# A change to a kernel

A Trainium2 kernel in raw Bass. Each change is traced through the code before it is run; then its result is given, and at the end why.

## The inputs

From the reference program:

~~~python
D_MODEL = 1024
BATCH = 1
SEQ = 1024
DEPTH = 2
CHUNK = 64
N_META = 16
N_A_LAYERS = DEPTH // 2
N_B_LAYERS = DEPTH - N_A_LAYERS
GDN_HEADS = 8
GDN_HEAD_DIM = 128
GDN_WIDTH = GDN_HEADS * GDN_HEAD_DIM
CONV_WIDTH = 4
SB_HEADS = 16
SB_HEAD_DIM = 64
SB_WIDTH = SB_HEADS * SB_HEAD_DIM
SB_BLOCK = 128
D_FF = -(-(8 * D_MODEL) // (3 * 256)) * 256
GDN_IN_COLS = 4 * GDN_WIDTH + 2 * GDN_HEADS
EPS = 1e-6
kernel_name = "yoco_gdn_stickbreaking_hybrid"
_drawn_inputs = setup_inputs
def setup_inputs(seed: int = 0) -> dict:
    key = jax.random.key(seed)
    ks = jax.random.split(key, 20)
    f32 = jnp.float32
    dense = lambda k, shape, fan_in: jax.random.normal(k, shape, f32) * (fan_in ** -0.5)
    gain = lambda k, shape: 1.0 + 0.02 * jax.random.normal(k, shape, f32)
    dt = jnp.exp(jax.random.uniform(ks[5], (N_A_LAYERS, GDN_HEADS), f32, math.log(1e-3), math.log(1e-1)))
    return {
        "x": jax.random.normal(ks[0], (BATCH, SEQ, D_MODEL), f32),
        "meta_tokens": jax.random.normal(ks[1], (N_META, D_MODEL), f32),
        "gdn_norm_g": gain(ks[2], (N_A_LAYERS, D_MODEL)),
        "gdn_w_in": dense(ks[3], (N_A_LAYERS, D_MODEL, GDN_IN_COLS), D_MODEL),
        "gdn_conv_w": dense(ks[4], (N_A_LAYERS, CONV_WIDTH, 3 * GDN_WIDTH), CONV_WIDTH),
        "gdn_a_log": jnp.log(jax.random.uniform(ks[6], (N_A_LAYERS, GDN_HEADS), f32, 1.0, 16.0)),
        "gdn_dt_bias": dt + jnp.log(-jnp.expm1(-dt)),
        "gdn_onorm_g": gain(ks[7], (N_A_LAYERS, GDN_HEAD_DIM)),
        "gdn_w_out": dense(ks[8], (N_A_LAYERS, GDN_WIDTH, D_MODEL), GDN_WIDTH),
        "kv_norm_g": gain(ks[9], (D_MODEL,)),
        "w_kv": dense(ks[10], (D_MODEL, 2 * SB_WIDTH), D_MODEL),
        "sb_norm_g": gain(ks[11], (N_B_LAYERS, D_MODEL)),
        "sb_w_q": dense(ks[12], (N_B_LAYERS, D_MODEL, SB_WIDTH), D_MODEL),
        "sb_w_o": dense(ks[13], (N_B_LAYERS, SB_WIDTH, D_MODEL), SB_WIDTH),
        "ffn_norm_g": gain(ks[14], (DEPTH, D_MODEL)),
        "ffn_w_gate_up": dense(ks[15], (DEPTH, D_MODEL, 2 * D_FF), D_MODEL),
        "ffn_w_down": dense(ks[16], (DEPTH, D_FF, D_MODEL), D_FF),
        "final_norm_g": gain(ks[17], (D_MODEL,)),
    }
def setup_inputs(seed=0):
    import zlib
    import numpy as np
    out = dict(_drawn_inputs(seed))
    spreads = {}
    factors = {'gdn_onorm_g': 4.438,
     'kv_norm_g': 5.395,
     'sb_norm_g': 8.0,
     'ffn_norm_g': 3.021,
     'final_norm_g': 2.872}
    for name, (base, spread) in spreads.items():
        noise = np.random.default_rng([zlib.crc32(name.encode()), seed]).standard_normal(out[name].shape)
        drawn = base * np.exp(spread * noise) if base else spread * noise
        out[name] = __import__('jax').numpy.asarray(drawn.astype(out[name].dtype))
    for name, factor in factors.items():
        out[name] = (out[name] * factor).astype(out[name].dtype)
    return out
~~~

## The kernel

This version passes the check below. Parts that the changes do not touch are left out, as marked.

~~~python
import concourse.bass as bass
from concourse import mybir
from contextlib import ExitStack
F32 = mybir.dt.float32
F32R = mybir.dt.float32r
BF16 = mybir.dt.bfloat16
ALU = mybir.AluOpType
ACT = mybir.ActivationFunctionType
D = 1024
KT = D // 128
SEQ = 1024
META = 16
L = SEQ + META
# ... lines 14 to 21 left out
BELOW = [(2, 4, 26, 2), (4, 8, 13, 4), (8, 16, 6, 8), (16, 32, 3, 16), (32, 40, 2, 32)]
# ... lines 23 to 27 left out
PAIRS = 8
ALL_CH = [(0, 348), (348, 346), (694, 346)]
SEQ_CH = [(META, 512), (META + 512, 512)]
# ... lines 31 to 33 left out
    def __init__(self, jobs, ring, chunks, prev, mm_jobs=None):
        self.jobs, self.ring, self.chunks, self.nch = jobs, ring, chunks, len(chunks)
# ... lines 36 to 41 left out
P_IN = Phase(32, 4, ALL_CH, None)
P_GO = Phase(8, 4, ALL_CH, P_IN)
P_F0 = Phase(6 * FG, 6, ALL_CH, P_GO, 4 * FG)
P_KV = Phase(16, 4, ALL_CH, P_F0)
P_Q = Phase(8, 4, SEQ_CH, P_KV)
P_O = Phase(8, 4, SEQ_CH, P_Q)
P_F1 = Phase(6 * FG, 6, SEQ_CH, P_O, 4 * FG)
TAKEN0 = {P_IN: 6, P_GO: 102, P_KV: 126, P_Q: 174, P_O: 190}
# ... lines 50 to 56 left out
UNITS = [(h, i) for big in (7, 6, 5, 4) for h in range(2) for i in (big, 7 - big)]
NU = len(UNITS)
# ... lines 59 to 76 left out
TURN_NO = turn_numbers()
def last_turn(U):
    return TURN_NO["P", U, len(TURNS[UNITS[U % NU][1]]) - 1]
def z_place(U):
    u = U % NU
    n = META + 128 * (UNITS[u][1] + 1)
    return (0 if u % 2 == 0 else 2048 - max(n, 512)), n
def down_banks(nch):
    return list(range(2 * nch, 8)) + list(range(nch, 2 * nch))
def trunk(nc, x, meta_tokens, gdn_norm_g, gdn_w_in, gdn_conv_w, gdn_a_log, gdn_dt_bias, gdn_onorm_g,
          gdn_w_out, kv_norm_g, w_kv, sb_norm_g, sb_w_q, sb_w_o, ffn_norm_g, ffn_w_gate_up,
# ... lines 88 to 96 stand in the diff
    w_kvv = w_kv.rearrange("(k p) n -> p k n", p=128)
    w_q = sb_w_q[0].rearrange("(k p) n -> p k n", p=128)
    w_o = sb_w_o[0].rearrange("(k p) n -> p k n", p=128)
    w_gu = [ffn_w_gate_up[i].rearrange("(k p) n -> p k n", p=128) for i in range(2)]
    w_dn = [ffn_w_down[i].rearrange("(t p) n -> t p n", p=128) for i in range(2)]
    ctx = ExitStack()
    with ctx:
        def sem(name):
            return ctx.enter_context(nc.semaphore(name))
        def keep(name, shape, dt=F32):
            return ctx.enter_context(nc.sbuf_tensor(name, shape, dt))
# ... lines 108 to 115 left out
        with ExitStack() as a:
            def over_x(name, shape, dt=F32):
                return a.enter_context(nc.sbuf_tensor(name, shape, dt))
# ... lines 119 to 123 left out
            with ExitStack() as b:
                b.enter_context(nc.sbuf_tensor("xpad", [128, KT, L], F32))
                obuf = b.enter_context(nc.sbuf_tensor("obuf", [128, 2, L], F32))
# ... lines 127 to 139 left out
            gact = over_x("gact", [128, L])
            aact = over_x("aact", [128, L])
            AH = over_x("AH", [128, 2, L], F32R)
            AL = over_x("AL", [128, 2, L], F32R)
            with ExitStack() as b:
                sqb = b.enter_context(nc.sbuf_tensor("sqb", [128, 2, KT, 348], F32))
            with ExitStack() as b:
                gB = b.enter_context(nc.sbuf_tensor("gB", [128, D], F32))
                fo = b.enter_context(nc.sbuf_tensor("fo", [128, 4, D], F32))
                fsq = b.enter_context(nc.sbuf_tensor("fsq", [128, 8], F32))
        with ExitStack() as a:
# ... lines 151 to 171 stand in the diff
            Xqk = head_only("Xqk", [128, 16, C])
            Xv = head_only("Xv", [128, 8, C])
            gBc = head_only("gBc", [128, 8, C])
# ... lines 175 to 178 left out
            onx = head_only("onx", [128, KT, L])
        XH = keep("XH", [128, KT, L], F32R)
        XL = keep("XL", [128, KT, L], F32R)
        with ExitStack() as a:
# ... lines 183 to 185 left out
        with ExitStack() as a:
            def gdn_const(name, shape, dt=F32):
                return a.enter_context(nc.sbuf_tensor(name, shape, dt))
# ... lines 189 to 194 left out
            wabH = gdn_const("wabH", [128, KT, 16], F32R)
            wabL = gdn_const("wabL", [128, KT, 16], F32R)
        with ExitStack() as a:
# ... lines 198 to 212 stand in the diff
            att("tpad", [128, 288])
            set_o = key_query("o")
            dvT1 = att("dvT1", [128, L])
            dV12 = [att(f"dV{i}", [128, 9, 256]) for i in range(2)]
            PB[1] = att("PB1", [128, 1152])
            Psm[1] = att("PS1", [128, 640])
            PTb[1] = att("PTb1", [128, 1056])
            PTs = [att(f"PTs{i}", [128, 544]) for i in range(2)]
        gpad = keep("gpad", [128, 2 * L + 512])
        with ExitStack() as a:
            def core(name, shape, dt=F32):
                return a.enter_context(nc.sbuf_tensor(name, shape, dt))
# ... lines 225 to 227 left out
            NT, Kde, V, U, attn, Qd, Kd = ([None, None] for _ in range(7))
# ... lines 229 to 262 left out
        raw_in = [sem(f"raw_in{s}") for s in range(6)]
        w_gain, w_hi, w_lo, mm_chunk, taken, d_mm, d_add = (sem(n) for n in (
            "w_gain", "w_hi", "w_lo", "mm_chunk", "taken", "d_mm", "d_add"))
        y_hi, y_lo, sq_r, acc_r, ss_r, ssln, r_r = (sem(n) for n in (
            "y_hi", "y_lo", "sq_r", "acc_r", "ss_r", "ssln", "r_r"))
        c_dt = sem("c_dt")
        x_in = [sem(f"x_in{i}") for i in range(3)]
        p_in, cst, cst2, x_tr, x_cpa, x_cpv, p_cp = (sem(n) for n in (
            "p_in", "cst", "cst2", "x_tr", "x_cpa", "x_cpv", "p_cp"))
        ab_in, ab_h, ab_l, ab_mm, ab_cp, sml = (sem(n) for n in (
            "ab_in", "ab_h", "ab_l", "ab_mm", "ab_cp", "sml"))
        conv = sem("conv")
        ob = sem("ob")
        stored = [sem("stored0"), sem("stored1")]
        gate_r, silu_g, gate_2, act_a, act_h, act_l = (sem(n) for n in (
            "gate_r", "silu_g", "gate_2", "act_a", "act_h", "act_l"))
        o_out = [sem(f"o_out{i}") for i in range(4)]
# ... lines 280 to 286 left out
        for n in ("ss kk tr x xu ft ks up op sp oss rn eg dec vt xc mh ml oc orn dm kn nt att u kd r us snew on "
                  "sq m0 lt qk sm2").split():
            cs[n] = [sem(f"c_{n}{g}") for g in range(2)]
        c_load, c_loadv, c_gb, c_gs, c_gate, c_s0, x_hi, x_lo = (sem(n) for n in (
# ... lines 291 to 301 left out
                return t[..., 0:96].rearrange(("p (m w) -> p m w" if len(t.shape) == 2 else "p h (m w) -> p h m w"), w=32)[..., 0:3:2, :]
            return t[..., 0:2 * b * count].rearrange(("p (m w) -> p m w" if len(t.shape) == 2 else "p h (m w) -> p h m w"),
                                                     w=2 * b)[..., 0:b]
# ... lines 305 to 316 stand in the diff
            return dV12[j % 2] if j else dV0
        def P_of(U):
            return (PB, Psm)[U % 2][U // 2 % 2]
# ... lines 320 to 325 left out
        def weights_of(ph, j):
            w = {P_GO: w_go, P_KV: w_kvv, P_Q: w_q, P_O: w_o}[ph]
# ... lines 328 to 330 left out
        TILES = [(0, META, 8)] + [(META + 128 * t, 128, t) for t in range(8)]
# ... lines 332 to 338 left out
        def _(sp):
# ... lines 340 to 349 left out
            sp.dma_start(xin[0:META, 8, :], meta_tokens).then_inc(x_in[0], 16)
# ... lines 351 to 358 left out
            sp.dma_start(alog[:, :], gdn_a_log[0:1, :].broadcast_to([C, 8])).then_inc(c_dt, 16)
            sp.dma_start(dtb[:, :], gdn_dt_bias[0:1, :].broadcast_to([C, 8])).then_inc(c_dt, 16)
            for j in range(4, 4 * GH):
# ... lines 362 to 366 left out
                if j == 30:
                    for b in range(2):
                        sp.wait_ge(stored[b], 8 * QKV)
# ... lines 370 to 372 left out
                    sp.dma_start(gBc[:, :, :], s_g[0:1].broadcast_to([128, 8, C])).then_inc(c_gb, 16)
            for b in range(2):
                sp.wait_ge(stored[b], 16 * 16)
# ... lines 376 to 381 left out
            for c in range(1, NC):
# ... lines 383 to 390 left out
                for g in range(2):
                    sp.wait_ge(cs["tr"][g], c)
# ... lines 393 to 396 left out
            for g in range(2):
                sp.wait_ge(cs["up"][g], NC - 1)
                sp.wait_ge(cs["r"][g], NC - 1)
                sp.wait_ge(cs["att"][g], NC)
# ... lines 401 to 408 left out
            def gate_up(ph, layer, s, col):
                sp.dma_start(slot3(raw[s]), w_gu[layer][:, :, ds(col, 128)]).then_inc(raw_in[s], 16)
            def down_rows(layer, s, row):
                sp.dma_start(raw[s][:, :], w_dn[layer][ds(row, 1)].rearrange("a p n -> p (a n)")).then_inc(raw_in[s], 16)
            def ffn(ph, layer, before):
                nch, DU = ph.nch, 8 * ph.nch
                d0 = 24 * FG * layer
                for s, col in ((0, 0), (1, FF), (2, 128), (3, FF + 128)):
                    sp.wait_ge(mm_chunk, before.mm0 + before.nch * (before.jobs - 3 + s))
# ... lines 418 to 442 left out
            for l in range(4, P_GO.jobs):
# ... lines 444 to 447 left out
            weight(P_KV, 0)
            for l in range(1, 4):
                sp.wait_ge(mm_chunk, P_KV.mm0 - 3 * (3 - l))
                weight(P_KV, l)
            plain(P_KV, 4)
            for l in range(4):
# ... lines 454 to 481 stand in the diff
            sp.wait_ge(t_z, NU * (PAIRS - 1))
            for l in range(4):
                weight(P_O, l)
            plain(P_O, 4)
            ffn(P_F1, 1, P_O)
            sp.dma_start(gB[:, :], final_norm_g.rearrange("(a n) -> a n", a=1).broadcast_to([128, D])).then_inc(c_dt, 16)
            for t in range(QB):
                sp.wait_ge(x_cpv, 9 + t + 1)
                sp.dma_start(out[0, t * 128:(t + 1) * 128, :], fo[:, t % 4, :]).then_inc(o_out[t % 4], 16)
# ... lines 491 to 497 stand in the diff
            pool.memset(ident[:, :], 0.0).then_inc(cst, 1)
            pool.memset(negm[:, :], 0.0).then_inc(cst, 1)
# ... lines 500 to 535 left out
            for i, (t0, n, _) in enumerate(TILES):
# ... lines 537 to 540 left out
                pool.tensor_tensor(sqx[:, i % 2, :, 0:n], hT[:, :, t0:t0 + n], hT[:, :, t0:t0 + n], ALU.mult).then_inc(sq_r, 1)
            def squares(h, g):
# ... lines 543 to 546 left out
                pool.tensor_tensor(sq[g][:, :, :].rearrange("p w (h j) -> p w h j", h=HG), src, src,
                                   ALU.mult).then_inc(cs["sq"][g], 1)
            for j, (h, s) in enumerate(IN_JOBS):
                pool.wait_ge(ob, j + 1)
                pool.dma_start(s_in_w[h + s * 8:h + s * 8 + 1].rearrange("t p c j -> p (t c) j"),
                               obuf[:, j % 2, :].rearrange("p (c j) -> p c j", j=C)).then_inc(stored[j % 2], 16)
# ... lines 553 to 562 left out
            def mask(c, k, g):
# ... lines 564 to 568 left out
                if v < 5:
                    n = WIDTH[v]
                    lt = by_head(LT[g][:, 256 * v:256 * v + 256])[:, :, 0:n]
                    _, _, count, width = BELOW[v]
# ... lines 573 to 584 left out
            def decayed(h, g, w):
# ... lines 586 to 590 left out
                pool.tensor_tensor(by_head(dst[:, :]), KQ[g][:, :, w, :], by_head(EG[g][:, :]), ALU.mult).then_inc(cs["qk"][g], 1)
            def fade(t, g):
# ... lines 593 to 598 left out
                pool.tensor_tensor(by_head(S[g][:, :]), by_head(S[g][:, :]),
                                   egl[:, t % 3, HG * g:HG * g + HG].unsqueeze(2).broadcast_to([128, HG, 128]),
                                   ALU.mult).then_inc(cs["sm2"][g], 1)
            for c in range(-1, NC):
                levels, t, h = c >= 0, c - 1, c + 1
                head = h < NC
# ... lines 605 to 640 left out
            def ffn(ph, layer):
# ... lines 642 to 644 left out
                with pool.Fori(0, FG) as g:
                    for t in range(2):
                        for ch, (t0, n) in enumerate(chs):
                            o = slice(t0 - t00, t0 - t00 + n)
                            pool.wait_ge(silu_g, g * (2 * nch) + (a0 + nch * t + ch + 1))
                            pool.tensor_tensor(gact[:, o], gact[:, o], rs[:, t0:t0 + n], ALU.mult).then_inc(gate_2, 1)
            accumulate(P_GO)
            ffn(P_F0, 0)
            for ch, (t0, n) in enumerate(ALL_CH):
# ... lines 654 to 692 stand in the diff
                pool.memset(PTs[h][:, 512:544], 0.0).then_inc(t_zero, 1)
# ... lines 694 to 713 stand in the diff
        def _(act):
            def hi(s, count):
                act.wait_ge(raw_in[s], count)
                act.activation(WH[s][:, :], raw[s][:, :], ACT.Copy).then_inc(w_hi, 1)
            def hi_scaled(s, count):
                act.wait_ge(w_gain, count)
                act.activation(WH[s][:, :], raw[s][:, :], ACT.Copy).then_inc(w_hi, 1)
            def rsqrt(dst, sums, i):
                act.wait_ge(ss_r, i + 1)
                act.activation(dst, sums, ACT.Ln, bias=epsc[:, 0:1], scale=1.0 / D).then_inc(ssln, 1)
# ... lines 724 to 727 left out
            for i, (t0, n, _) in enumerate(TILES):
                act.wait_ge(x_tr, 2 * i + 3)
                act.activation(hT[:, 0:4, t0:t0 + n], PS[:, 2 * (i % 3), :].rearrange("p (k n) -> p k n", k=4)[:, :, 0:n],
                               ACT.Copy).then_inc(x_cpa, 1)
                act.wait_ge(x_cpa, i + 1)
                act.wait_ge(x_cpv, i + 1)
                act.activation(YH[:, :, t0:t0 + n], hT[:, :, t0:t0 + n], ACT.Copy).then_inc(y_hi, 1)
                if i:
                    u0, un, _ = TILES[i - 1]
# ... lines 737 to 743 left out
            act.activation(wabH[:, :, :], wab[:, :, :], ACT.Copy).then_inc(ab_h, 1)
            hi_scaled(2, 3)
            hi_scaled(3, 4)
            def in_job(j):
# ... lines 748 to 750 left out
                else:
                    act.wait_ge(taken, TAKEN0[P_IN] + 3 * (j + 1))
                if j > 1:
                    act.wait_ge(stored[b], 16 * (j // 2))
                act.activation(obuf[:, b, :], cac[:, :], ACT.Silu).then_inc(ob, 1)
                if j + 4 < len(IN_JOBS):
                    hi_scaled(j % 4, j + 5)
            def norms(h, g):
# ... lines 759 to 762 left out
                act.activation(rr[:, :, :], PS[:, b0:b0 + 2, 0:GW], ACT.Ln, bias=epsc[:, 0:1]).then_inc(cs["rn"][g], 1)
# ... lines 764 to 773 left out
            act.activation(t80[1][:, :, :], t80[1][:, :, :], ACT.Ln, bias=epsc[0:C, 1:2]).then_inc(sml, 1)
# ... lines 775 to 816 left out
            def result(t, g):
                act.wait_ge(cs["op"][g], t + 1)
                if t:
                    act.wait_ge(cs["oss"][g], t)
                    act.wait_ge(cs["on"][g], 2 * t)
                act.activation(osq[g][:, :], PS[:, 4 + g + 2 * (t == NC - 1), 0:GW], ACT.Square).then_inc(cs["oc"][g], 1)
                act.activation(o[g][:, :], PS[:, 4 + g + 2 * (t == NC - 1), 0:GW], ACT.Copy).then_inc(cs["oc"][g], 1)
# ... lines 824 to 838 left out
            for c in range(-1, NC + 1):
                levels, t, h = 0 <= c < NC, c - 1, c + 1
                tail, head = 0 <= t, h < NC
# ... lines 842 to 881 left out
            def residual(ph, nxt):
# ... lines 883 to 885 left out
                for l in range(ph.jobs):
                    for ch, (t0, n) in enumerate(ph.chunks):
                        act.wait_ge(taken, TAKEN0[ph] + PLACE[ph][l, ch] + 1)
# ... lines 889 to 898 left out
            def ffn(ph, layer):
# ... lines 900 to 910 left out
                def high(g, t):
                    act.wait_ge(act_a, g * (2 * nch) + (a0 + nch * (t + 1)))
                    act.wait_ge(d_mm, g * DU + d0)
                    act.activation(AH[:, t, 0:W], aact[:, 0:W], ACT.Copy).then_inc(act_h, 1)
# ... lines 915 to 936 left out
            hi_scaled(1, 34)
            last_high(FG - 1, 1)
            act.preload_act_table_set(LOG_EXP)
            for ch, (t0, n) in enumerate(ALL_CH):
                act.wait_ge(d_add, 24 * (FG - 1) + 8 * (ch + 1))
                act.activation(YH[:, :, t0:t0 + n], hT[:, :, t0:t0 + n], ACT.Copy).then_inc(y_hi, 1)
# ... lines 943 to 945 left out
                if ch == 1:
                    hi_scaled(2, 35)
# ... lines 948 to 966 stand in the diff
                if U > 3:
                    act.wait_ge(t_tr, last_turn(U - 4) + 1)
                act.activation(P_of(U)[:, 0:n], PSf[:, z0:z0 + n], ACT.Sigmoid, scale=-0.125).then_inc(t_kp, 1)
            def take_turned(U, g):
                k0, nb = TURNS[UNITS[U % NU][1]][g]
                n = TURN_NO["P", U, g]
                act.wait_ge(t_tr, n + 1)
                if U > 3:
                    act.wait_ge(t_pv, U // 4 * 2 - 1 + U % 2)
                if n == last_turn(U):
                    act.wait_ge(t_zero, 6)
                    act.activation(PT_of(U)[0:META, tail_of(U):tail_of(U) + 32], PS[0:META, 4 + n % 2, 128 * nb + 96:128 * nb + 128], ACT.Copy)
                act.activation(PT_of(U)[:, 128 * k0:128 * (k0 + nb)], PS[:, 4 + n % 2, 0:128 * nb], ACT.Copy).then_inc(t_ca, 1)
            def take_values(j, g):
                k0, nb = V_PARTS[g]
                n = TURN_NO["V", j, g]
                rows = META if g == 2 else 128
                act.wait_ge(t_tr, n + 1)
                act.wait_ge(t_zero, 2 if j == 0 else 10)
                if j > 2:
                    act.wait_ge(t_pv, NU // 2 * (j - 1))
# ... lines 988 to 999 stand in the diff
                take_turned(unit, 0)
                if unit + 3 < PAIRS * NU:
                    kept(unit + 3)
                for g in range(1, parts):
                    take_turned(unit, g)
# ... lines 1005 to 1018 stand in the diff
            result(0)
            residual(P_O, P_F1)
            last_high = ffn(P_F1, 1)
            last_high(FG - 1, 1)
            act.preload_act_table_set(LOG_EXP)
            for t in range(QB):
# ... lines 1025 to 1030 left out
                act.activation(fsq[:, t:t + 1], fsq[:, t:t + 1], ACT.Ln, bias=epsc[:, 0:1], scale=1.0 / D).then_inc(ssln, 1)
# ... lines 1032 to 1034 left out
        def _(dve):
            def lo(s, count):
                dve.wait_ge(w_hi, count)
                dve.tensor_tensor(WL[s][:, :], raw[s][:, :], WH[s][:, :].bitcast(F32), ALU.subtract).then_inc(w_lo, 1)
            def gain(s, col, count):
                dve.wait_ge(raw_in[s], count)
                dve.tensor_tensor(slot3(raw[s]), slot3(raw[s]), pvec[:, col:col + KT].unsqueeze(2).broadcast_to([128, KT, 128]),
                                  ALU.mult).then_inc(w_gain, 1)
# ... lines 1043 to 1046 left out
            def low(i):
                t0, n, _ = TILES[i]
                dve.wait_ge(y_hi, i + 1)
                dve.tensor_tensor(YL[:, :, t0:t0 + n], hT[:, :, t0:t0 + n], YH[:, :, t0:t0 + n].bitcast(F32),
                                  ALU.subtract).then_inc(y_lo, 1)
# ... lines 1052 to 1065 left out
            dve.tensor_tensor(wab[:, :, :], wab[:, :, :], pvec[:, GN:GN + KT].unsqueeze(2).broadcast_to([128, KT, 16]),
                              ALU.mult).then_inc(ab_h, 1)
            lo(1, 2)
            dve.wait_ge(ab_h, 2)
            dve.tensor_tensor(wabL[:, :, :], wab[:, :, :], wabH[:, :, :].bitcast(F32), ALU.subtract).then_inc(ab_l, 1)
# ... lines 1071 to 1074 left out
            for ch, (t0, n) in enumerate(ALL_CH):
                dve.wait_ge(ab_mm, ch + 1)
                dve.wait_ge(r_r, 9)
                dve.tensor_tensor(abT[:, t0:t0 + n], PS[0:16, 3 + ch, 0:n], rsA[0:16, t0:t0 + n], ALU.mult).then_inc(ab_cp, 1)
# ... lines 1079 to 1106 left out
            def unit(h, g):
# ... lines 1108 to 1218 left out
                dve.tensor_tensor(o[g][:, :], o[g][:, :], ro[g][:, :], ALU.mult).then_inc(cs["on"][g], 1)
# ... lines 1220 to 1228 left out
            for c in range(-1, NC + 1):
                levels, t, h = 0 <= c < NC, c - 1, c + 1
                tail, head = 0 <= t, h < NC
# ... lines 1232 to 1313 left out
            def ffn(ph, layer):
# ... lines 1315 to 1327 left out
                def up(g, t):
# ... lines 1329 to 1337 left out
                    dve.tensor_tensor(AL[:, t, 0:W], aact[:, 0:W], AH[:, t, 0:W].bitcast(F32), ALU.subtract).then_inc(act_l, 1)
# ... lines 1339 to 1386 left out
            def result(t):
                z = PS[:, :, :].rearrange("p b n -> p (b n)")[:, 512 * OUT_BANK[t]:512 * OUT_BANK[t] + D]
                if t == 0:
                    dve.wait_ge(c_dt, 48)
                dve.wait_ge(r_r, R_END + t + 1)
                dve.scalar_tensor_tensor(fo[:, t % 4, :], z, fsq[:, t:t + 1], gB[:, :], ALU.mult, ALU.mult).then_inc(x_cpv, 1)
# ... lines 1393 to 1397 left out
                    dve.tensor_tensor(sqb[:, b, 0:w, 0:n], sqb[:, b, 0:w, 0:n], sqb[:, b, w:2 * w, 0:n], ALU.add).then_inc(acc_r, 1)
            def scan(U):
                n = z_place(U)[1]
# ... lines 1401 to 1406 stand in the diff
                squares(1)
                squares(2)
                for l in range(P_KV.jobs + P_Q.jobs):
                    ph, m, b = (P_KV, l, l % 2) if l < P_KV.jobs else (P_Q, l - P_KV.jobs, l % 2)
# ... lines 1411 to 1417 stand in the diff
                            dve.wait_ge(r_r, R0[P_F0] + ch + 1)
                        dve.wait_ge(mm_chunk, ph.mm0 + ph.nch * m + ch + 1)
# ... lines 1420 to 1425 stand in the diff
                        nx = l + 4
                        gain(nx % 4, KVN if nx < P_KV.jobs else SBN, 16 * (P_KV.slot0[nx % 4] + nx // 4 + 1))
# ... lines 1428 to 1430 left out
            def outputs(j, ch):
                dve.wait_ge(t_pv, NU // 2 * j + 8 - ch)
                if j:
                    dve.wait_ge(t_ol, j)
# ... lines 1435 to 1445 stand in the diff
                    lo(u // 2 - 4, P_O.job0 + u // 2 - 3)
            for ch in (1, 0):
                outputs(PAIRS - 1, ch)
                dve.wait_ge(t_oh, PAIRS + 1 - ch)
                cols = slice(META + 512 * ch, META + 512 * ch + 512)
                dve.tensor_tensor(XL[:, PAIRS - 1, cols], oT[:, 512 * ch:512 * ch + 512], XH[:, PAIRS - 1, cols].bitcast(F32),
                                  ALU.subtract).then_inc(t_ol, 1)
# ... lines 1453 to 1457 left out
        def _(pe):
# ... lines 1459 to 1677 left out
            for c in range(-1, NC + 1):
                levels, t, h = 0 <= c < NC, c - 1, c + 1
                tail, head = 0 <= t, h < NC
# ... lines 1681 to 1718 left out
            def residual(ph, nxt):
# ... lines 1720 to 1735 left out
                for ch, (t0, n) in enumerate(nxt.chunks):
                    pe.wait_ge(y_lo, Y0[ph] + 8 + ch)
                    pe.wait_ge(taken, TAKEN0[ph] + nch * (ph.jobs - 2) + ch + 1)
# ... lines 1739 to 1741 left out
                pe.wait_ge(taken, TAKEN0[ph] + nch * ph.jobs)
            def total(ph, ch):
                t0, n = ph.chunks[ch]
                pe.wait_ge(acc_r, ACC0[ph] + ph.nch * (ph.jobs - 2) + ch + 1)
# ... lines 1746 to 1748 left out
            def ffn(ph, layer):
# ... lines 1750 to 1794 left out
                with pe.Fori(0, FG - 1) as g:
                    body(g, False)
                body(FG - 1, True)
# ... lines 1798 to 1808 stand in the diff
                while c0 < n:
                    c1 = min(n, c0 + 512 - (z0 + c0) % 512)
                    m0 = max(c0, n - 128)
                    z = PSf[:, z0 + c0:z0 + c1]
                    pe.matmul(z, q, KL[h][:, c0:c1], start=True, stop=False)
                    m = pe.matmul(z, q, KH[h][:, c0:c1], start=False, stop=m0 >= c1)
                    if m0 < c1:
                        m = pe.matmul(PSf[:, z0 + m0:z0 + c1], identb[:, :], maskb[:, m0 - n + 128:c1 - n + 128],
                                      start=False, stop=True)
                    c0 = c1
                m.then_inc(t_z, 1)
# ... lines 1820 to 1826 stand in the diff
                    pe.wait_ge(taken, TAKEN0[P_Q] + 2 * (P_Q.jobs - 2))
                for k in range(nb):
                    rn = META if g == 2 else 128
                    m = pe.transpose(PS[0:rn, 4 + n % 2, 128 * k:128 * k + 128],
                                     dvT_of(j)[:, 128 * (k0 + k):128 * (k0 + k) + rn], ident[:, :])
                m.then_inc(t_tr, 1)
            def turn(U, g):
                i = UNITS[U % NU][1]
                k0, nb = TURNS[i][g]
                n = TURN_NO["P", U, g]
                if n < 5:
                    pe.wait_ge(taken, TAKEN0[P_Q] + 2 * P_Q.jobs - 4 + n)
                pe.wait_ge(t_ca, n - 1)
                pe.wait_ge(t_p, U + 1)
                P = P_of(U)
# ... lines 1842 to 1845 left out
                m.then_inc(t_tr, 1)
            def weigh(U):
                j, u = divmod(U, NU)
                i = UNITS[u][1]
                V, P, r0 = dV_of(j), (PT_of(U - 2), PT_of(U)), tail_of(U)
                bank, c0 = 6 + i // 4, 128 * (i % 4)
                pe.wait_ge(t_ca, last_turn(U) + 1)
                if u < 4 and j:
                    pe.wait_ge(t_ot, 4 * j - 2 + 2 * (u % 2))
# ... lines 1855 to 1861 left out
                m.then_inc(t_pv, 1)
# ... lines 1863 to 1950 left out
~~~

## The check

Each version is built for the chip and then run in the instruction-level simulator with its race detector on. The run must end, and the outputs must be finite and agree with the reference within bounds. A version can fail by a data race, a semaphore race, a deadlock, NaN or inf, wrong values, a read of memory that it has not written, or a refusal by the build. The simulator fills memory that was never written with NaN and refuses most reads of bytes that still belong to an earlier tile.

## Change 1, to the kernel above

~~~diff
--- before.py
+++ after.py
@@ -88,9 +88,12 @@
           ffn_w_down, final_norm_g, out):
     ds = bass.ds
     s_in = nc.dram_tensor("s_in", (NC, 128, 32 * C), F32).ap()
-    s_kv = nc.dram_tensor("s_kv", (16, 128, L), F32).ap()
+    s_kh = nc.dram_tensor("s_kh", (8, 128, L), F32).ap()
+    s_kl = nc.dram_tensor("s_kl", (8, 128, L), F32).ap()
+    s_dv = nc.dram_tensor("s_dv", (8, 128, L), F32).ap()
     s_g = nc.dram_tensor("s_g", (NC, 8, C), F32).ap()
-    s_q = nc.dram_tensor("s_q", (8, 128, SEQ), F32).ap()
+    s_qh = nc.dram_tensor("s_qh", (8, 128, SEQ), F32).ap()
+    s_ql = nc.dram_tensor("s_ql", (8, 128, SEQ), F32).ap()
     s_in_w = s_in.rearrange("c p (t j) -> t p c j", t=32)
     w_in = gdn_w_in[0].rearrange("(k p) n -> p k n", p=128)
     w_go = gdn_w_out[0].rearrange("(k p) n -> p k n", p=128)
@@ -151,21 +154,15 @@
             def att_x(name, shape, dt=F32):
                 return a.enter_context(nc.sbuf_tensor(name, shape, dt))
             dvT0 = att_x("dvT0", [128, L])
-            with ExitStack() as b:
-                kraw0 = [b.enter_context(nc.sbuf_tensor(f"krawp{i}", [128, L], F32)) for i in range(2)]
             KL0 = [att_x(f"KLp{i}", [128, L], F32R) for i in range(2)]
             KH0 = [att_x(f"KHp{i}", [128, L], F32R) for i in range(2)]
-            att_x("ppad", [128, L])
-            vT = att_x("vT", [128, L])
-            bias0 = att_x("bias0", [128, 2, 8])
-            qraw0 = att_x("qraw0", [128, SEQ])
+            partH = [att_x(f"partH{i}", [128, L], F32R) for i in range(2)]
+            partL = [att_x("partL0", [128, L], F32R), None]
             att_x("opad", [128, 2 * L])
             QS0 = [att_x(f"QSp{i}", [128, SEQ], F32R) for i in range(2)]
             att_x("qpad", [128, 32])
             dV0 = att_x("dVp", [128, 9, 256])
-            att_x("bpad", [128, 816])
-            bias1 = att_x("bias1", [128, 2, 8])
-            qraw1 = att_x("qraw1", [128, SEQ])
+            partL[1] = att_x("partL1", [128, L], F32R)
         with ExitStack() as a:
             def head_only(name, shape):
                 return a.enter_context(nc.sbuf_tensor(name, shape, F32))
@@ -198,15 +195,14 @@
             def att(name, shape, dt=F32):
                 return a.enter_context(nc.sbuf_tensor(name, shape, dt))
             def key_query(tag):
-                with ExitStack() as b:
-                    kr = [b.enter_context(nc.sbuf_tensor(f"kraw{tag}{i}", [128, L], F32)) for i in range(2)]
-                return (kr, [att(f"KL{tag}{i}", [128, L], F32R) for i in range(2)],
+                return ([att(f"KL{tag}{i}", [128, L], F32R) for i in range(2)],
                         [att(f"KH{tag}{i}", [128, L], F32R) for i in range(2)],
                         [att(f"QS{tag}{i}", [128, SEQ], F32R) for i in range(2)])
             oT = att("oT", [128, SEQ])
             att("rpad", [128, 16])
             PB = [att("PB0", [128, 1152]), None]
-            att("epad", [128, 400])
+            bias = att("bias", [128, PAIRS, 2, 8])
+            att("epad", [128, 400 - 16 * PAIRS])
             set_e = key_query("e")
             Psm = [att("PS0", [128, 640]), None]
             PTb = [att("PTb0", [128, 1056]), None]
@@ -305,12 +301,14 @@
         def split(t, v):
             return t.rearrange(("p (m w) -> p m w" if len(t.shape) == 2 else "p h (m w) -> p h m w"), w=BELOW[v][3])
         t_load = [sem("t_load0"), sem("t_load1")]
-        (t_vload, t_hi, t_lo, t_dv, t_zero, t_z, t_kp, t_p, t_tr, t_ca, t_pv, t_ot, t_oh, t_ol) = (
-            sem(f"t_{n}") for n in "vload hi lo dv zero z kp p tr ca pv ot oh ol".split())
+        (t_vload, t_hi, t_lo, t_zero, t_z, t_kp, t_p, t_tr, t_ca, t_pv, t_ot, t_oh, t_ol) = (
+            sem(f"t_{n}") for n in "vload hi lo zero z kp p tr ca pv ot oh ol".split())
         PSf = PS[:, :, :].rearrange("p b n -> p (b n)")
         def keys_of(j):
-            return (kraw0, KL0, KH0, QS0) if j == 0 else (set_o if j % 2 else set_e)
-        qraw, bias = [qraw0, qraw1], [bias0, bias1]
+            return (KL0, KH0, QS0) if j == 0 else (set_o if j % 2 else set_e)
+        PARTS = [2] * 8 + [1] * 8 + [2] * 8
+        def stored_by(l):
+            return 16 * (16 + sum(PARTS[l % 2:l + 1:2]))
         def dvT_of(j):
             return dvT1 if j else dvT0
         def dV_of(j):
@@ -454,28 +452,29 @@
                 sp.wait_ge(mm_chunk, P_Q.mm0 - 3 * (3 - l))
                 weight(P_Q, l)
             def load_pair(j):
+                KL, KH, QS = keys_of(j)
                 for b in range(2):
+                    head = slice(64 * b, 64 * b + 64)
                     for half in range(2):
                         rows = slice(64 * half, 64 * half + 64)
-                        sp.dma_start(keys_of(j)[0][b][rows, :], s_kv[j, 64 * b:64 * b + 64]).then_inc(t_load[b], 16)
-                        sp.dma_start(qraw[b][rows, :], s_q[j, 64 * b:64 * b + 64]).then_inc(t_load[b], 16)
+                        sp.dma_start(KL[b][rows, :].bitcast(F32), s_kl[j, head]).then_inc(t_load[b], 16)
+                        sp.dma_start(QS[b][rows, :].bitcast(F32), (s_qh, s_ql)[half][j, head]).then_inc(t_load[b], 16)
+                        sp.dma_start(KH[b][rows, :].bitcast(F32), s_kh[j, head]).then_inc(t_load[b], 16)
             def load_v(j):
-                sp.dma_start(vT[:, :], s_kv[8 + j]).then_inc(t_vload, 16)
+                sp.dma_start(dvT_of(j)[:, :], s_dv[j]).then_inc(t_vload, 16)
             for l in range(4, P_Q.jobs):
                 sp.wait_ge(mm_chunk, P_Q.mm0 + P_Q.nch * (l - 3))
                 weight(P_Q, l)
                 if l == 5:
-                    sp.wait_ge(stored[0], 16 * (16 + 9))
-                    sp.wait_ge(stored[1], 16 * (16 + 8))
+                    sp.wait_ge(stored[0], stored_by(16))
                     load_pair(0)
                     load_v(0)
             sp.wait_ge(mm_chunk, P_O.mm0)
-            for b in range(2):
-                sp.wait_ge(stored[b], 16 * 28)
             for j in range(1, PAIRS):
-                sp.wait_ge(t_dv, 4 * j)
+                sp.wait_ge(stored[j % 2], stored_by(16 + j))
+                if j > 1:
+                    sp.wait_ge(t_tr, TURN_NO["V", j - 1, 2] + 1)
                 load_v(j)
-                sp.wait_ge(t_lo, 4 * j)
                 if j > 1:
                     sp.wait_ge(t_z, NU * (j - 1))
                 load_pair(j)
@@ -491,7 +490,7 @@
             for b in range(4):
                 sp.wait_ge(o_out[b], 32)
             for b in range(2):
-                sp.wait_ge(stored[b], 16 * 28)
+                sp.wait_ge(stored[b], stored_by(22 + b))
         @block.gpsimd
         def _(pool):
             pool.memset(ones[:, :], 1.0).then_inc(cst, 1)
@@ -654,39 +653,19 @@
                 pool.wait_ge(y_hi, Y0[P_F0] + ch + 1)
                 pool.tensor_tensor(YL[:, :, t0:t0 + n], hT[:, :, t0:t0 + n], YH[:, :, t0:t0 + n].bitcast(F32),
                                    ALU.subtract).then_inc(y_lo, 1)
-            with pool.Fori(0, 4) as i:
-                for s in range(4):
-                    pool.wait_ge(taken, i * 12 + (TAKEN0[P_KV] + 3 * (s + 1)))
-                    pool.dma_start(s_kv[ds(i * 4 + s, 1)].rearrange("a p n -> p (a n)"), obuf[:, s % 2, :]).then_inc(stored[s % 2], 16)
-            def split_keys(j, b):
-                kr, KL, KH, QS = keys_of(j)
-                pool.wait_ge(t_hi, 4 * j + 2 * b + 2)
-                pool.tensor_tensor(KL[b][:, :], kr[b][:, :], KH[b][:, :].bitcast(F32), ALU.subtract).then_inc(t_lo, 1)
-                pool.wait_ge(t_lo, 4 * j + 2 * b + 1)
-                pool.tensor_tensor(QS[b][64:128, :], qraw[b][64:128, :], QS[b][64:128, :].bitcast(F32),
-                                   ALU.subtract).then_inc(t_lo, 1)
-                pool.wait_ge(t_lo, 4 * j + 2 * b + 2)
-            def value_steps(j):
-                d = dvT_of(j)
-                pool.wait_ge(t_vload, 16 * (j + 1))
-                if j > 1:
-                    pool.wait_ge(t_tr, TURN_NO["V", j - 1, 2] + 1)
-                    pool.wait_ge(t_ot, 4 * (j - 1))
-                pool.tensor_tensor(d[:, 1:L], vT[:, 0:L - 1], vT[:, 1:L], ALU.subtract).then_inc(t_dv, 1)
-                pool.tensor_scalar(d[:, 0:1], vT[:, 0:1], -1.0, None, ALU.mult).then_inc(t_dv, 1)
-                pool.tensor_copy(bias[j % 2][:, 0, :], vT[:, 0:SEQ].rearrange("p (i q) -> p i q", q=128)[:, :, 127]).then_inc(t_dv, 1)
-                pool.tensor_copy(bias[j % 2][:, 1, :], vT[:, META:L].rearrange("p (i q) -> p i q", q=128)[:, :, 127]).then_inc(t_dv, 1)
-            for m in range(P_Q.jobs):
-                pool.wait_ge(taken, TAKEN0[P_Q] + 2 * (m + 1))
-                pool.dma_start(s_q[m], obuf[:, m % 2, 0:SEQ]).then_inc(stored[m % 2], 16)
-                if m == 3:
+            def store(l):
+                m, b, n = l % 8, l % 2, L if l < 16 else SEQ
+                pool.wait_ge(t_lo, l + 1)
+                if l // 8 != 1:
+                    pool.dma_start((s_kh, None, s_qh)[l // 8][m], partH[b][:, 0:n].bitcast(F32)).then_inc(stored[b], 16)
+                    pool.dma_start((s_kl, None, s_ql)[l // 8][m], partL[b][:, 0:n].bitcast(F32)).then_inc(stored[b], 16)
+                else:
+                    pool.dma_start(s_dv[m], partL[b][:, :].bitcast(F32)).then_inc(stored[b], 16)
+            for l in range(23):
+                store(l)
+                if l == 19:
                     pool.memset(dV0[:, 0:8, 64:192], 0.0).then_inc(t_zero, 1)
                     pool.memset(dV0[:, 8, :], 0.0).then_inc(t_zero, 1)
-                    value_steps(0)
-                if m == 4:
-                    split_keys(0, 0)
-                if m == 5:
-                    split_keys(0, 1)
             pool.wait_ge(mm_chunk, P_O.mm0)
             for h in range(2):
                 pool.memset(PTb[h][:, 1024:1056], 0.0).then_inc(t_zero, 1)
@@ -694,20 +673,7 @@
             for d in dV12:
                 pool.memset(d[:, 0:8, 64:192], 0.0).then_inc(t_zero, 1)
                 pool.memset(d[:, 8, :], 0.0).then_inc(t_zero, 1)
-            for b in range(2):
-                pool.wait_ge(stored[b], 16 * 28)
-            def result(j):
-                pool.wait_ge(t_ot, 4 * (j + 1))
-                pool.tensor_copy(XH[:, j, META:L], oT[:, :]).then_inc(t_oh, 1)
-                pool.wait_ge(t_oh, j + 1)
-                pool.tensor_tensor(XL[:, j, META:L], oT[:, :], XH[:, j, META:L].bitcast(F32), ALU.subtract).then_inc(t_ol, 1)
-            for j in range(PAIRS):
-                if j:
-                    result(j - 1)
-                if j < PAIRS - 1:
-                    value_steps(j + 1)
-                    split_keys(j + 1, 0)
-                    split_keys(j + 1, 1)
+            store(23)
             accumulate(P_O)
             ffn(P_F1, 1)
         @block.scalar
@@ -948,19 +914,19 @@
                     hi_scaled(3, 36)
             for ch, (t0, n) in enumerate(ALL_CH):
                 rsqrt(rs[:, t0:t0 + n], PS[:, 6 + ch % 2, 0:n], R0[P_F0] + ch)
-            def split_keys(j, b):
-                kr, _, KH, QS = keys_of(j)
-                act.wait_ge(t_load[b], 64 * (j + 1))
-                if j:
-                    act.wait_ge(t_z, max(NU * (j - 1), 3))
-                act.activation(KH[b][:, :], kr[b][:, :], ACT.Copy).then_inc(t_hi, 1)
-                act.activation(QS[b][:, :], qraw[b][:, :], ACT.Copy).then_inc(t_hi, 1)
-            for l in range(4, P_KV.jobs + P_Q.jobs):
-                hi_scaled(l % 4, 32 + l + 1)
-                if l == 21:
-                    split_keys(0, 0)
-                if l == 22:
-                    split_keys(0, 1)
+            def high_part(l):
+                b, n = l % 2, L if l < 16 else SEQ
+                if l // 8 == 1:
+                    return
+                done = TAKEN0[P_KV] + 3 * (l + 1) if l < 16 else TAKEN0[P_Q] + 2 * (l - 15)
+                act.wait_ge(taken, done)
+                if l > 1:
+                    act.wait_ge(stored[b], stored_by(l - 2))
+                act.activation(partH[b][:, 0:n], obuf[:, b, 0:n], ACT.Copy).then_inc(t_hi, 1)
+            for l in range(23):
+                high_part(l)
+                if l < 20:
+                    hi_scaled(l % 4, 32 + l + 5)
             def kept(U):
                 z0, n = z_place(U)
                 act.wait_ge(t_z, U + 1)
@@ -988,12 +954,19 @@
                 act.activation(dV_of(j)[0:rows, k0:k0 + nb, :].rearrange("p k (q c) -> p k q c", c=64)[:, :, 0:4:3, :],
                                PS[0:rows, 4 + n % 2, 0:128 * nb].rearrange("p (k q c) -> p k q c", q=2, c=64),
                                ACT.Copy).then_inc(t_ca, 1)
+            def pair_result(j):
+                act.wait_ge(t_ot, 4 * (j + 1))
+                if j == 5:
+                    for b in range(2):
+                        act.wait_ge(stored[b], stored_by(22 + b))
+                act.activation(XH[:, j, META:L], oT[:, :], ACT.Copy).then_inc(t_oh, 1)
             kept(0)
             take_values(0, 0)
             take_values(0, 1)
             kept(1)
             take_values(0, 2)
             kept(2)
+            high_part(23)
             for unit in range(PAIRS * NU):
                 j, u = divmod(unit, NU)
                 parts = len(TURNS[UNITS[u][1]])
@@ -1005,14 +978,15 @@
                 if j < PAIRS - 1:
                     if u in V_SLOT:
                         take_values(j + 1, V_SLOT[u])
-                    if u in (3, 7):
-                        split_keys(j + 1, u // 4)
+                    if u == 4 and j:
+                        pair_result(j - 1)
+                elif u == 4:
+                    pair_result(j - 1)
                 elif u in (5, 7):
                     hi(u // 2 - 2, 16 * (P_O.slot0[u // 2 - 2] + 1))
             act.preload_act_table_set(LOG_EXP)
             def result(ch):
                 act.wait_ge(t_ot, 4 * PAIRS - 2 * ch)
-                act.wait_ge(t_lo, 4 * PAIRS)
                 act.activation(XH[:, PAIRS - 1, META + 512 * ch:META + 512 * ch + 512], oT[:, 512 * ch:512 * ch + 512],
                                ACT.Copy).then_inc(t_oh, 1)
             result(1)
@@ -1401,6 +1375,21 @@
                 dve.wait_ge(t_kp, U + 1)
                 P = P_of(U)[:, 0:n][:, ::-1]
                 dve.tensor_tensor_scan(P, P, P, 1.0, ALU.mult, ALU.bypass).then_inc(t_p, 1)
+            def low_part(l):
+                m, b, n = l % 8, l % 2, L if l < 16 else SEQ
+                x = obuf[:, b, 0:n]
+                if l > 1:
+                    dve.wait_ge(stored[b], stored_by(l - 2))
+                if l // 8 == 1:
+                    dve.wait_ge(taken, TAKEN0[P_KV] + 3 * (l + 1))
+                    d = partL[b][:, :].bitcast(F32)
+                    dve.tensor_tensor(d[:, 1:L], x[:, 0:L - 1], x[:, 1:L], ALU.subtract)
+                    dve.tensor_scalar(d[:, 0:1], x[:, 0:1], -1.0, None, ALU.mult)
+                    dve.tensor_copy(bias[:, m, 0, :], x[:, 0:SEQ].rearrange("p (i q) -> p i q", q=128)[:, :, 127])
+                    dve.tensor_copy(bias[:, m, 1, :], x[:, META:L].rearrange("p (i q) -> p i q", q=128)[:, :, 127]).then_inc(t_lo, 1)
+                else:
+                    dve.wait_ge(t_hi, l + 1 if l < 8 else l - 7)
+                    dve.tensor_tensor(partL[b][:, 0:n], x, partH[b][:, 0:n].bitcast(F32), ALU.subtract).then_inc(t_lo, 1)
             def project():
                 lo(2, P_KV.job0 + 3)
                 gain(3, KVN, 16 * (P_KV.slot0[3] + 1))
@@ -1411,7 +1400,10 @@
                     if l == P_KV.jobs + P_Q.jobs - 1:
                         scan(0)
                         scan(1)
-                    dve.wait_ge(stored[b], 16 * ((32 + l) // 2))
+                    if l > 1:
+                        dve.wait_ge(t_lo, l - 1)
+                    else:
+                        dve.wait_ge(stored[b], 16 * 16)
                     for ch, (t0, n) in enumerate(ph.chunks):
                         o0 = t0 - ph.chunks[0][0]
                         if l == 0:
@@ -1420,6 +1412,8 @@
                         bank = ph.nch * b + ch if ph is P_KV else q_bank(m, ch)
                         dve.tensor_tensor(obuf[:, b, o0:o0 + n], PS[:, bank, 0:n], rs[:, t0:t0 + n],
                                           ALU.mult).then_inc(taken, 1)
+                    if l:
+                        low_part(l - 1)
                     if l + 3 < P_KV.jobs + P_Q.jobs:
                         lo((l + 3) % 4, P_KV.job0 + l + 4)
                     if l + 4 < P_KV.jobs + P_Q.jobs:
@@ -1435,11 +1429,18 @@
                 src = PS[:, 6 + ch, :].rearrange("p (i q) -> p i q", q=128)
                 dst = oT[:, 512 * ch:512 * ch + 512].rearrange("p (i q) -> p i q", q=128)
                 for w, (q0, q1) in enumerate(((0, 96), (96, 128))):
-                    v = bias[j % 2][:, w, 4 * ch:4 * ch + 4].unsqueeze(2).broadcast_to([128, 4, q1 - q0])
+                    v = bias[:, j, w, 4 * ch:4 * ch + 4].unsqueeze(2).broadcast_to([128, 4, q1 - q0])
                     dve.tensor_tensor(dst[:, :, q0:q1], src[:, :, q0:q1], v, ALU.add).then_inc(t_ot, 1)
+            def pair_result(j):
+                dve.wait_ge(t_oh, j + 1)
+                dve.tensor_tensor(XL[:, j, META:L], oT[:, :], XH[:, j, META:L].bitcast(F32), ALU.subtract).then_inc(t_ol, 1)
             for unit in range(2, PAIRS * NU):
                 j, u = divmod(unit, NU)
                 scan(unit)
+                if unit == 4:
+                    low_part(23)
+                if j and u == 7:
+                    pair_result(j - 1)
                 if j and u in (1, 2):
                     outputs(j - 1, 2 - u)
                 if j == PAIRS - 1 and u in (8, 10):
@@ -1798,11 +1799,11 @@
             def scores(U):
                 j, u = divmod(U, NU)
                 h, i = UNITS[u]
-                _, KL, KH, QS = keys_of(j)
+                KL, KH, QS = keys_of(j)
                 z0, n = z_place(U)
                 q = QS[h][:, 128 * i:128 * i + 128]
                 if u in (0, 2):
-                    pe.wait_ge(t_lo, 4 * j + u + 2)
+                    pe.wait_ge(t_load[u // 2], 96 * (j + 1))
                 if U > 1:
                     pe.wait_ge(t_kp, U - 1 if u else U)
                 c0 = 0
@@ -1820,7 +1821,7 @@
             def turn_values(j, g):
                 k0, nb = V_PARTS[g]
                 n = TURN_NO["V", j, g]
-                pe.wait_ge(t_dv, 4 * (j + 1))
+                pe.wait_ge(t_vload, 16 * (j + 1))
                 if n > 1:
                     pe.wait_ge(t_ca, n - 1)
                 else:
~~~

### Trace

1. Hunks in order.
- DRAM: `s_kv`, `s_q` become `s_kh`, `s_kl`, `s_dv`, `s_qh`, `s_ql`.
- Overlay: `krawp`, `vT`, `qraw*`, `bias0/1` go; `partH`, `partL` come.
- Attention set: raw keys go; `bias` [128, 8, 2, 8] is cut from `epad`.
- Semaphores: `t_dv` goes; `PARTS`, `stored_by` come.
- SP: `load_pair` issues six DMAs per `b`; `load_v` loads the finished difference; the waits on `t_dv` and `t_lo` go.
- Pool: stores only; splitting, `value_steps` and `result` go.
- ACT: `high_part`, `pair_result`.
- DVE: `low_part`, `pair_result`, one bias table.
- PE: `scores` waits on `t_load`, `turn_values` on `t_vload`.

2. Space, in floats. New overlay: `dvT0` 1040, `KL0` to 3120, `KH0` to 5200, `partH` to 7280, `partL0` to 8320, `opad` to 10400, `QS0` to 12448, `qpad` to 12480, `dV0` to 14784, `partL1` to 15824. Old end: 14784 + 816 + 16 + 1024 = 16640, the size of `XH` plus `XL`. The three old items `ppad`, `vT`, `bias0`+`qraw0` are 3120, equal to `partH` plus `partL0`, so nothing behind them moves. `bias` 128 plus `epad` 272 is 400. The build gains no space need here. What else lies under `bias` during P_KV stands in omitted lines; no fault rests on it.

3. Do `partH`/`partL` land on live bytes from the feed-forward or `sqb`? The first write waits, directly or through `t_hi`, for `taken` of job 0, whose chunks waited `r_r` for all three sums. Those sums follow the PE reads of `sqb`, so the old contents are spent.

4. Stage loop counts. `PARTS` gives `stored_by(16)` = 16*(16 + 8 + 4 + 2) = 480 on slot 0. Can store(18) supply some of it early? `low_part(18)` waits `stored_by(16)` before incrementing `t_lo`, and store(18) needs `t_lo` 19. So the stores of one slot never overlap across jobs, and 480 is exact. `t_hi`: job 16 is the ninth high part, and `l - 7` = 9.

5. Reuse of `obuf`. At l = 2 the DVE waits `t_lo` 1, so `low_part(0)` finished; it had waited `t_hi` 1, so ACT's read finished too. At l = 10, job 8 has no high part and `t_lo` 9 covers its DVE reads. The last: `low_part(23)` at unit 4 waits `t_hi` 16 from `high_part(23)`. Overwriting `obuf` through `XL` rows 0 and 1 comes only at unit (1,7) and (2,7), after both readers; ACT's reader precedes its `t_oh`.

6. Value branch of `low_part`: three instructions have no increment, the fourth increments `t_lo`. The Trainium skill page on PSUM states that the VectorE queue is strict FIFO, and columns 0 and 1:L are disjoint. The input's own-engine hazard is closed by `dve.wait_ge(taken, ...)`. All operands are SBUF; the shapes [128, 8] agree.

7. Could the stage loop deadlock? ACT `high_part(l)` needs `taken` for job l, and only then converts weights for job l + 4. DVE iteration l needs the weights of job l, whose `lo` ran at iteration l - 3 and whose ACT half followed `high_part(l - 4)`. `low_part(l - 1)` needs `stored_by(l - 3)`, which the pool reaches after `t_lo` l - 2. No cycle.

8. `pair_result`. At (j,4) ACT waits `t_ot` 4j; DVE gives that at (j,2), needing `t_pv` 8j and scan (j,2), both behind ACT's position. DVE at (j,7) waits `t_oh` j, and `kept` for that unit was issued before. Counts: seven pair results, then 8 and 9 for `result(1)`, `result(0)`, matching `PAIRS + 1 - ch`. Writing rows 5 to 7 over `partH`/`partL0` and the tail of `partL1`: ACT at j == 5 waits both `stored` totals, and DVE follows through `t_oh`.

9. Key loads. Rows: both halves of `KH` and `KL` get the head's high and low parts; `QS` rows 0:64 get `s_qh`, 64:128 `s_ql`, as the deleted split made them. Two halves times three DMAs is 96 per pair on `t_load[b]`; `pe.wait_ge(t_load[u // 2], 96 * (j + 1))` agrees. The unread question of how the builder treats DMA-written F32R is not settled by any printed line.

10. Buffer reuse of a key set: `sp.wait_ge(t_z, NU * (j - 1))` with NU = 16. For j = 3 it is 32, so all scores of pair 1, the last reader of `set_o`, are done. The bytes are safe.

11. Is the count on `t_load` also safe? Old order: `sp.wait_ge(t_lo, 4 * j)` stood before `load_pair(j)`, and `t_lo` 4j followed ACT's wait on `t_load` for pair j - 1. That wait proved the previous pair had landed. It is removed. At j = 2, SP waits `stored[0]`, `t_tr` for V of pair 1, and `t_z` 16. `t_z` 16 means scores 0 to 15, which waited only for 96. `t_tr` there follows `t_vload`, a different semaphore. The `stored` wait concerns stores.

12. So SP may issue `load_pair(2)` while DMAs of `load_pair(1)` are still outstanding, both adding to `t_load[0]`. PE in `scores(16)` waits for 192. Pair 2's increments can fill what pair 1 has not yet posted. The Trainium skill's DMA page describes exactly this: with two DMAs in flight on one semaphore, engines that finish the later DMA early can satisfy the wait for the earlier. Being on the same SP queue does not help, since completion is not FIFO per issuing engine. The same holds for each later j and for `t_load[1]` at unit 18 of a pair.

13. `t_vload` may have a like gap: `load_v(j)` for j > 1 waits for V of pair j - 1 to be transposed, which proves its arrival. For j = 1 the wait is skipped by `if j > 1`; P_O.mm0 and `stored[1]` say nothing printed about `load_v(0)` having landed, while `turn_values(0, g)` waits for 16. The former `t_dv` 4 covered it. PE's order around those transposes is in omitted lines, so step 12 is the firmer case.

14. Forecast. The bytes, space and circular waits close; the removed `t_lo` wait leaves the increments of consecutive pairs on `t_load` unordered with the waits of 192 and beyond. In time pair 1 will usually have landed long before, so values would probably come out right, but the race detector judges order, not luck. A semaphore race is expected, with `t_vload` possibly reported first since it occurs earlier.

Verdict before the run: it fails with a semaphore race (chance of passing: 17 in 100).

### Result

The version failed with a semaphore race.

~~~text
SemaphoreRace: PE (I-17442) waits for semaphore $229 t_load0 >= 192, which can be met by SP (I-452) (incremented it to 112), SP (I-453) (incremented it to 128), SP (I-454) (incremented it to 144), SP (I-455) (incremented it to 160), SP (I-456) (incremented it to 176), SP (I-457) (incremented it to 192) and also by SP (I-453) (incremented it to 128), SP (I-454) (incremented it to 144), SP (I-455) (incremented it to 160), SP (I-456) (incremented it to 176), SP (I-457) (incremented it to 192), SP (I-468) (incremented it to 208): on hardware the wait may pass after either.
~~~

## Trying a fix

Steps 11 and 12 found it: PE's wait for `t_load0` at 192 counts pair 1's six DMAs (112 to 192), while pair 2's I-468 (208) is unordered. SP must see `96 * j` before `load_pair(j)`; `t_vload` needs `16 * j` before `load_v(j)`, the possible gap in step 13.

~~~diff
--- before.py
+++ after.py
@@ -475,7 +475,10 @@
                 if j > 1:
                     sp.wait_ge(t_tr, TURN_NO["V", j - 1, 2] + 1)
+                sp.wait_ge(t_vload, 16 * j)
                 load_v(j)
                 if j > 1:
                     sp.wait_ge(t_z, NU * (j - 1))
+                for b in range(2):
+                    sp.wait_ge(t_load[b], 96 * j)
                 load_pair(j)
             sp.wait_ge(t_z, NU * (PAIRS - 1))
~~~

Each later pair's increments now follow all the increments that PE's wait for the pair before counts, on both `t_load` semaphores and on `t_vload`. SP waits only for DMAs it has already issued, whose issue needs nothing later, so no circular wait arises. No space changes. The remaining risk is a second fault hidden behind the first, such as what likely lies under `bias` during P_KV or under key sets now written by DMA; that risk looks moderate. Chance of passing: 80 in 100.

The patched version passed the check.

The run confirms that no fault is left for the checker; it was not run on a chip. The `t_load` waits cure the fault, giving up overlap between loads of consecutive pairs. "`t_vload` needs `16 * j`" is too strong: for j > 1 the `t_tr` wait already proves arrival, and for j = 1 the need rests on left-out PE lines.

## Why change 1 failed

The deciding rule is on the Trainium skill's DMA page: two DMAs in flight on one semaphore can meet a wait meant for the earlier, and completion is not FIFO per issuing engine. Before the change, `sp.wait_ge(t_lo, 4 * j)` protected these lines, because `t_lo` followed `t_hi`, which followed ACT's `t_load` wait. A chip could let PE read stale keys; how often was not measured.

The trace in hindsight. Steps 11 and 12 decided it.

Step 12 is false in "`t_load[1]` at unit 18 of a pair": a pair has units 0 to 15, and the wait is at u = 2 (overall unit 18 for pair 1). Step 8 is false in "the tail of `partL1`": by step 2's offsets it spans 6464 to 7504 inside `XL`, across rows 6 and 7, so nearly all of it is overwritten. Step 7 is false for l = 8 to 15 in "ACT `high_part(l)` needs `taken` for job l": there `if l // 8 == 1: return` leaves before that wait; its conclusion of no cycle stands.

Step 13's `t_vload` doubt rested on left-out PE lines. The message names only `t_load0`, and the patched version adds a `t_vload` wait as well. The `obuf` overlap in step 5 rested partly on left-out allocations.

To carry over. When a change deletes an intermediate stage between DMA loads and their consumer, check whether the deleted stage's semaphore also proved that the previous batch had landed before the next batch incremented the same DMA semaphore. If it did, and both batches still raise one semaphore while the consumer waits for the previous batch's count alone, the next batch's increments must again be ordered, either after the consumer's wait for the previous batch or after the increments which that wait counts; either order is enough.
